# A change to a kernel

A Trainium2 kernel in raw Bass. Each change is traced through the code before it is run; then its result is given, and at the end why.

## The inputs

From the reference program:

~~~python
D_MODEL = 1024
BATCH = 1
SEQ = 1024
DEPTH = 2
DEC_BATCH = 1
DEC_SEQ = 64
PAST_LEN = 512
CHUNK = 64
QBLK = 128
N_A = DEPTH // 2
N_B = DEPTH - N_A
H_A = 8
DK_A = 64
DV_A = 2 * DK_A
QA = H_A * 2 * DK_A
H_B = 16
KV_B = 4
G_B = H_B // KV_B
DH_B = 64
D_FF = 2816
CONV_W = 3
PLE_DIM = 256
N_BUCKETS = 32
MAX_DIST = 128
EPS = 1e-6
NEG = -1e30
kernel_name = "yoco_diffattn_fox_stream_step"
_drawn_inputs = setup_inputs
def setup_inputs(seed: int = 0) -> dict:
    key = jax.random.key(seed)
    ks = jax.random.split(key, 32)
    def nrm(k, shape, scale):
        return jax.random.normal(k, shape, jnp.float32) * scale
    D = D_MODEL
    return {
        'x_prompt': nrm(ks[0], (BATCH, SEQ, D), 1.0),
        'x_sample': nrm(ks[1], (DEC_BATCH, DEC_SEQ, D), 1.0),
        'p_prompt': nrm(ks[2], (DEPTH, BATCH, SEQ, PLE_DIM), 1.0),
        'p_sample': nrm(ks[3], (DEPTH, DEC_BATCH, DEC_SEQ, PLE_DIM), 1.0),
        'cache_a_k': nrm(ks[4], (N_A, DEC_BATCH, H_A, PAST_LEN, 2 * DK_A), 1.0),
        'cache_a_v': nrm(ks[5], (N_A, DEC_BATCH, H_A, PAST_LEN, DV_A), 1.0),
        'cache_b_k': nrm(ks[6], (DEC_BATCH, KV_B, PAST_LEN, DH_B), 1.0),
        'cache_b_v': nrm(ks[7], (DEC_BATCH, KV_B, PAST_LEN, DH_B), 1.0),
        'cache_b_logf': jax.nn.log_sigmoid(nrm(ks[8], (DEC_BATCH, H_B, PAST_LEN), 1.0) + 2.0),
        'state_ffn_conv': nrm(ks[9], (DEPTH, DEC_BATCH, CONV_W - 1, 2 * D_FF), 1.0),
        'attn_norm': 1.0 + nrm(ks[10], (DEPTH, D), 0.01),
        'w_qkv_a': nrm(ks[11], (N_A, D, 3 * QA), D ** -0.5),
        'lambda_qk': nrm(ks[12], (N_A, 4, DK_A), 0.1),
        'subln_a': 1.0 + nrm(ks[13], (N_A, DV_A), 0.01),
        'w_o_a': nrm(ks[14], (N_A, H_A * DV_A, D), (H_A * DV_A) ** -0.5),
        'rel_bias': nrm(ks[15], (N_BUCKETS, H_A), 0.5),
        'kv_norm': 1.0 + nrm(ks[16], (D,), 0.01),
        'w_kvf_b': nrm(ks[17], (D, 2 * KV_B * DH_B + H_B), D ** -0.5),
        'b_f': 2.0 + nrm(ks[18], (H_B,), 0.1),
        'w_q_b': nrm(ks[19], (N_B, D, H_B * DH_B), D ** -0.5),
        'w_o_b': nrm(ks[20], (N_B, H_B * DH_B, D), (H_B * DH_B) ** -0.5),
        'ffn_norm': 1.0 + nrm(ks[21], (DEPTH, D), 0.01),
        'w_ffn_in': nrm(ks[22], (DEPTH, D, 2 * D_FF), D ** -0.5),
        'ffn_conv_w': nrm(ks[23], (DEPTH, CONV_W, 2 * D_FF), CONV_W ** -0.5),
        'ffn_conv_b': nrm(ks[24], (DEPTH, 2 * D_FF), 0.01),
        'w_ffn_out': nrm(ks[25], (DEPTH, D_FF, D), D_FF ** -0.5),
        'ple_norm': 1.0 + nrm(ks[26], (DEPTH, D), 0.01),
        'w_ple_gate': nrm(ks[27], (DEPTH, D, D), D ** -0.5),
        'w_ple_proj': nrm(ks[28], (DEPTH, PLE_DIM, D), PLE_DIM ** -0.5),
        'final_norm': 1.0 + nrm(ks[29], (D,), 0.01),
    }
def setup_inputs(seed=0):
    import zlib
    import numpy as np
    out = dict(_drawn_inputs(seed))
    spreads = {}
    factors = {'cache_b_logf': 28.199,
     'attn_norm': 4.536,
     'subln_a': 7.956,
     'kv_norm': 23.065,
     'ffn_norm': 5.054,
     'ffn_conv_b': 7.19,
     'ple_norm': 64.0,
     'final_norm': 34.438,
     'cache_a_k': 8.0,
     'cache_a_v': 8.0,
     'cache_b_k': 3.498,
     'cache_b_v': 5.118,
     'b_f': 3.295}
    for name, (base, spread) in spreads.items():
        noise = np.random.default_rng([zlib.crc32(name.encode()), seed]).standard_normal(out[name].shape)
        drawn = base * np.exp(spread * noise) if base else spread * noise
        out[name] = __import__('jax').numpy.asarray(drawn.astype(out[name].dtype))
    for name, factor in factors.items():
        out[name] = (out[name] * factor).astype(out[name].dtype)
    return out
~~~

## The kernel

This version passes the check below. Parts that the changes do not touch are left out, as marked.

~~~python
from contextlib import ExitStack
import numpy as np
import concourse.bass as bass
from concourse import mybir
F32 = mybir.dt.float32
F32R = mybir.dt.float32r
ALU = mybir.AluOpType
ACT = mybir.ActivationFunctionType
AX = mybir.AxisListType
P = 128
D = 1024
KT = D // P
TP, TS = 1024, 64
T = TP + TS
# ... lines 15 to 27 left out
RELW = 384
CHUNK = 1024
# ... lines 30 to 70 left out
    kind, s = AT_STEP[t]
    head = h + (t >= 6)
    return (kind, head, s) if head < HA else None
def job_number(kind, h, s):
    if h == 0 and s == 0:
        return "KQV".index(kind)
    n = AT_STEP.index((kind, s))
    return 3 + 9 * (h - (n >= 6)) + n
# ... lines 79 to 82 left out
    kind, s = TOKENS[t]
# ... lines 84 to 131 left out
def program(nc, x_prompt, x_sample, p_prompt, p_sample, cache_a_k, cache_a_v, cache_b_k, cache_b_v,
# ... lines 133 to 138 left out
    with ctx:
        base = (nc.sbuf_base + 63) // 64 * 64
        names = [0]
        def place(word, shape, dt=F32):
            names[0] += 1
            return nc.alloc_sbuf_tensor_at(f"t{names[0]}", shape, dt, offset=base + 4 * word).ap()
        X0, H0, W0 = 0, KT * T, 3 * KT * T
# ... lines 146 to 152 left out
        ident = place(C0, [P, P])
        ident_r = place(C0 + 128, [P, P], F32R)
        mean_w = place(C0 + 256, [P, P])
# ... lines 156 to 158 left out
        causal_r = place(C0 + 1152, [P, P], F32R)
# ... lines 160 to 168 left out
        lsum = small[:, 22:24]
        lexp = small[:, 24:26]
        zero = small[:, 26:27]
        eps_col = small[:, 27:28]
        eps_mean = small[:, 28:29]
        one = small[:, 29:30]
        pick = small[:, 32:48]
        S0 = C0 + 1600
        rows_in = place(S0, [P, 7, P])
        rel_in = place(S0 + 896, [32, 8])
        rel_wide = place(S0 + 904, [32, 8, P])
        onehot = place(S0 + 1928, [32, RELW])
        causal_in = place(S0 + 2312, [P, P])
        lam_in = place(S0 + 2440, [P, 256])
        lam_prod = place(S0 + 2696, [P, 128])
# ... lines 184 to 189 stand in the diff
        hn = [place(N0 + 384 * s, [P, 384]) for s in range(5)]
        hn_late = [place(N0 + 2048 + 384 * s, [P, 384]) for s in range(3)]
        rstd = place(N0 + 3 * T, [P, T])
# ... lines 193 to 203 left out
        k_raw = place(S0 + 8064, [P, 384])
        v_raw = place(S0 + 8448, [P, 384])
        kc_raw = place(S0 + 8832, [P, 4, P])
# ... lines 207 to 212 stand in the diff
        oa_high = [place(N0 + 2048 + T + 384 * s, [P, 384], F32R) for s in range(2)]
        osq = place(N0 + 3904, [P, P])
        qkv_hi = [place(W0 + 2 * CHUNK * kind, [P, CHUNK], F32R) for kind in range(3)]
        qkv_lo = [place(W0 + 2 * CHUNK * kind + CHUNK, [P, CHUNK], F32R) for kind in range(3)]
# ... lines 217 to 248 left out
        kk_lo = place(N0, [P, NK], F32R)
        ck_raw = place(N0 + 1600, [P, 4, P])
        lcat = place(N0 + 2 * T, [16, PAST + TS])
        yb = place(H0, [P, KT, T])
        ytok = [place(S0 + 1024 * s, [P, D]) for s in range(4)]
        assert 4 * max(N0 + 4 * T, S0 + 17152 + 2 * T) + base <= nc.sbuf_usable_end, (
            4 * (N0 + 4 * T) + base, nc.sbuf_usable_end)
        ps = ctx.enter_context(nc.psum_tensor("ps", [P, 8, 512], F32))
        psf = ps[:, :, :].rearrange("p a b -> p (a b)")
        rel_dram = nc.dram_tensor("rel_rows_dram", [P, 8, RELW], F32, kind="Internal")
# ... lines 259 to 266 left out
        def sem(name):
            return ctx.enter_context(nc.semaphore(name))
        rows_loaded, consts_loaded = sem("rows_loaded"), sem("consts_loaded")
# ... lines 270 to 277 stand in the diff
        sq_done, acc_done, mean_done, rstd_done = sem("sq_done"), sem("acc_done"), sem("mean_done"), sem("rstd_done")
# ... lines 279 to 286 stand in the diff
        k_stored, v_stored = [sem(f"k_stored{s}") for s in range(3)], [sem(f"v_stored{s}") for s in range(3)]
        oa_round, oa_split = sem("oa_round"), sem("oa_split")
# ... lines 289 to 314 left out
        ln_done, oln_done = sem("ln_done"), sem("oln_done")
# ... lines 316 to 319 left out
        NORMS = [G_ATTN, G_FFN, G_PLE, None, G_FFN + 8, G_PLE + 8, G_FIN]
# ... lines 321 to 333 left out
        def _(sp):
            for src, r in ((attn_norm, G_ATTN), (ffn_norm, G_FFN), (ple_norm, G_PLE)):
                sp.dma_start(rows_in[r:r + 16, 0, :], src.rearrange("l (k p) -> (l k) p", p=P)).then_inc(rows_loaded, 16)
            for src, r in ((kv_norm, G_KV), (final_norm, G_FIN)):
                sp.dma_start(rows_in[r:r + 8, 0, :], src.rearrange("(k p) -> k p", p=P)).then_inc(rows_loaded, 16)
            for l in range(2):
                w_rows = ffn_conv_w[l].rearrange("j (n p) -> (j n) p", p=P)
                sp.dma_start(rows_in[0:88, 1 + 3 * l, :], w_rows[0:88, :]).then_inc(rows_loaded, 16)
                sp.dma_start(rows_in[0:44, 2 + 3 * l, :], w_rows[88:132, :]).then_inc(rows_loaded, 16)
                sp.dma_start(rows_in[44:88, 2 + 3 * l, :], ffn_conv_b[l].rearrange("(n p) -> n p", p=P)).then_inc(rows_loaded, 16)
                sp.dma_start(rows_in[0:88, 3 + 3 * l, :],
                             state_ffn_conv[l, 0].rearrange("r (n p) -> (r n) p", p=P)).then_inc(rows_loaded, 16)
            def load_chunk(c, i, per, dst, src):
                if not (isinstance(i, int) and i == 0 and c < 2):
                    sp.wait_ge(w_split, reg(i, per, c - 1))
                sp.dma_start(dst, src).then_inc(w_loaded[c % 2], 16)
            def columns_chunk(c, i, per, w, n0, n=P):
                dst = w_raw[c % 2][:, :].rearrange("p (k n) -> p k n", n=P)[:, :, 0:n]
                load_chunk(c, i, per, dst, w.rearrange("(k p) n -> p k n", p=P)[:, :, bass.ds(n0, n)])
            def rows_chunk(c, i, per, w, r0, half):
                dst = w_raw[c % 2][:, :].rearrange("p (k n) -> p k n", n=512)
# ... lines 355 to 366 stand in the diff
                sp.dma_start(kc_raw, head_rows(cache_a_k[0, 0], h, slice(0, 4))).then_inc(kc_loaded, 16)
            def load_cached_values(h):
# ... lines 369 to 371 left out
            def load_bias(h):
# ... lines 373 to 376 left out
                sp.dma_start(bias[h % 2], skewed(rel_dram, h)).then_inc(bias_loaded, 16)
# ... lines 378 to 394 left out
            def load_output_a(s):
                a, w = SEGS[s]
                sp.wait_ge(job_done, job_number("V", 7, s) + 1)
# ... lines 398 to 400 left out
                    sp.dma_start(h_lo[:, h0:h1, a:a + w].bitcast(F32), oal_dram[:, h0:h1, a:a + w]).then_inc(oa_loaded[s], 16)
            for kind in range(3):
# ... lines 403 to 408 stand in the diff
            qkv_chunk(0, 1)
            for h in range(HA):
# ... lines 411 to 429 left out
                else:
                    sp.wait_ge(job_done, job_number("K", 7, 2) + 1)
# ... lines 432 to 567 left out
        def _(pool):
# ... lines 569 to 585 left out
            def round_up(c, i=0, per=0):
                slot = c % 2
                by_act = sum(f_chunks - 1 for f in (f0, f1) if c > f)
                pool.tensor_tensor(w_hi[slot], w_raw[slot], zero.broadcast_to([P, CHUNK]), ALU.add).then_inc(w_high, 1)
                pool.wait_ge(w_high, reg(i, per, c + 1 - by_act))
            def take_rest(c):
                slot = c % 2
                pool.tensor_tensor(w_lo[slot][:, :], w_raw[slot][:, :], w_hi[slot][:, :].bitcast(F32),
                                   ALU.subtract).then_inc(w_split, 1)
            def weigh(c, gain):
# ... lines 596 to 598 left out
                rows = w_raw[slot].rearrange("p (k n) -> p k n", n=P)
                pool.tensor_tensor(rows, rows, gains[:, gain:gain + KT].unsqueeze(2).broadcast_to([P, KT, P]),
                                   ALU.mult).then_inc(w_gained, 1)
                pool.wait_ge(w_gained, c - at["K"][0] + 1)
            def splits(first, end, ffn=None):
                pairs = (end - first) // 2
                with pool.Fori(0, pairs) as i:
                    split(first, i, 2, ffn)
                    split(first + 1, i, 2, ffn)
                if (end - first) % 2:
# ... lines 609 to 621 stand in the diff
                pool.wait_ge(k_rawed, 3 * h + s + 1)
                pool.tensor_tensor(k_lo[:, a:a + w], k_raw[:, 0:w], k_hi[:, a:a + w].bitcast(F32), ALU.subtract).then_inc(k_low, 1)
            def mask_bias(h):
                pool.wait_ge(bias_loaded, 16 * (h + 1))
                pool.memset(bias[h % 2][0:64, 192:256], NEG).then_inc(bias_masked, 1)
            def split_output_a(h, s):
# ... lines 628 to 634 left out
                else:
                    pool.wait_ge(job_done, 72)
                    hi, lo = h_hi[:, 7, a:a + w], h_lo[:, 7, a:a + w]
# ... lines 638 to 643 stand in the diff
            keys_rest(0, 0)
            for n in range(TILES_A + 4):
                h, t = divmod(n, 9)
# ... lines 647 to 743 left out
        def _(pe):
# ... lines 745 to 763 left out
            def row_jobs(c, i, per, hi, lo, freed, jobs_before, always=False, ready=None, banks=4):
                for half in range(2):
                    slot = (c + half) % 2
                    pe.wait_ge(w_split, reg(i, per, c + half + 1))
                    for n in range(4):
                        for s, (a, w) in enumerate(SEGS):
                            j = 12 * half + 3 * n + s
# ... lines 771 to 775 left out
                            for k in range(2):
                                cc = 512 * k + 128 * n
                                m = three(out, w_hi[slot][:, cc:cc + 128], w_lo[slot][:, cc:cc + 128],
# ... lines 779 to 814 stand in the diff
                    pe.wait_ge(by, freed)
                for b, src in enumerate(srcs):
                    rows = src.shape[0]
                    m = pe.transpose(ps[:, bank, 128 * b:128 * b + rows], src, ident[0:rows, 0:rows])
# ... lines 819 to 823 left out
            def turn_a(kind, index, srcs):
# ... lines 825 to 827 left out
                else:
                    pe.wait_ge(rel_copied, 8)
                for b, src in enumerate(srcs):
                    m = pe.transpose(ps[:, 4 + i % 2, 128 * b:128 * b + 128], src, ident[:, :])
                m.then_inc(t_done, 1)
            def tokens_a(kind, index):
# ... lines 834 to 837 left out
                raw, rawed = (k_raw, k_rawed) if kind == "K" else (v_raw, v_rawed)
                s = index % 3
                pe.wait_ge(rawed, index + 1)
                turn_a(kind, index, [raw[:, a0 - 384 * s:a0 - 384 * s + 128] for a0, _ in BLOCKS[3 * s:3 * s + 3]])
# ... lines 842 to 848 left out
            def scores_a(n):
# ... lines 850 to 865 left out
                for c0, c1, kh, kl, kc in pieces:
                    for term, (q, k) in enumerate(((q_hi, kh), (q_hi, kl), (q_lo, kh))):
                        for m in range(2):
                            rows = slice(64 * m, 64 * m + 64)
# ... lines 870 to 999 left out
            def queries_b(U, first, end):
                c = cb + U
                for e in range(first, end):
                    s, k = divmod(e, KT)
# ... lines 1004 to 1007 left out
                        pe.wait_ge(qkv_kept, 24 + 3 * U + s)
                    mm = three(ps[:, 7, 0:w], w_hi[c % 2][:, 128 * k:128 * k + 128], w_lo[c % 2][:, 128 * k:128 * k + 128],
# ... lines 1010 to 1016 stand in the diff
                c0 = at[f"F{l}"][0]
                u0, a0 = 3 * NU * l, ADDS[f"F{l}"]
                norm(1 if l == 0 else 4)
# ... lines 1020 to 1038 left out
                for kind in range(2):
                    pe.transpose(ps[0:88, kind, 0:P], tail[:, 88 * kind:88 * kind + 88], ident[:, :]).then_inc(tail_turned, 1)
            def ple(l):
# ... lines 1042 to 1046 left out
                for k in range(2):
                    for s in range(3):
                        j = 3 * k + s
                        for b in range(3):
                            rows = P if 3 * s + b < 8 else TS
# ... lines 1052 to 1140 left out
            norm(6)
            for b, (a0, _) in enumerate(BLOCKS):
                if b % 3 == 0:
                    pe.wait_ge(hn_done, 24 * 6 + KT * (b // 3 + 1))
                for half in range(2):
                    g = 2 * b + half
                    if g >= 4:
                        pe.wait_ge(y_kept_a if half else y_kept_v, b - 1)
                    for k in range(4):
                        m = pe.transpose(ps[:, 4 + g % 4, 128 * k:128 * k + 128], yb[:, 4 * half + k, a0:a0 + 128], ident[:, :])
                    m.then_inc(y_turned, 1)
        @block.scalar
        def _(act):
            def wait_column_job(c, g, i, per_c, per_g, s):
                if s < 2:
                    act.wait_ge(gemm_done, reg(i, per_g, g + s + 1))
# ... lines 1157 to 1163 stand in the diff
            def squares(n, x_sem, x_count, x_step):
                for k in range(KT):
                    act.wait_ge(x_sem, x_count + x_step * (k + 1))
                    square(n, k)
            def root(n, s):
# ... lines 1169 to 1176 stand in the diff
                a, w = SEGS[j // KT]
                act.wait_ge(hn_done, 24 * n + j + 1)
                act.activation(h_hi[:, j % KT, a:a + w], hn[j % 5][:, 0:w], ACT.Copy).then_inc(hh_done, 1)
            def norm_high(n):
                for j in range(24):
                    if j in (0, 2, 5):
# ... lines 1183 to 1215 stand in the diff
                    if j in (0, 2, 5):
                        root(0, (0, 2, 5).index(j))
                    a, w = SEGS[j // KT]
# ... lines 1219 to 1224 stand in the diff
                    i = SLOT_A["P", k]
                    w = 128 * len(blocks)
                    act.wait_ge(t_done, i + 1)
                    if k >= 2:
                        act.wait_ge(pv_done, k - 1)
                    act.activation(aT[:, k % 2, 0:w], ps[:, 4 + i % 2, 0:w], ACT.Copy).then_inc(t_high, 1)
            def exponentials_a(n, m):
                t = n % 9
                w = 128 * (t + 1) if t < 8 else PAST + TS
                col = 2 * (n % 2) + m
                act.wait_ge(max_done, 2 * n + m + 1)
                act.activation(p_a[n % 2][:, m, 0:w], psf[:, 1024 * m:1024 * m + w], ACT.Exp,
                               bias=negmax[:, col:col + 1], accum_out=zsum[:, col:col + 1]).then_inc(exp_done, 1)
            def output_scale(n):
                c, b = 2 * (n % 4), n % 2
                act.wait_ge(o_done, n + 1)
                act.activation(osq, otok[b], ACT.Square, scale=rz[:, c:c + 1], accum_out=ssq[:, b:b + 1]).then_inc(osq_done, 1)
                act.wait_ge(osq_done, n + 1)
                act.activation(orstd[:, b:b + 1], ssq[:, b:b + 1], ACT.Ln, bias=eps_col).then_inc(oln_done, 1)
                act.wait_ge(oln_done, n + 1)
                act.activation(orstd[:, b:b + 1], orstd[:, b:b + 1], ACT.Exp, scale=-0.5).then_inc(orstd_done, 1)
            def job_kept(kind, h, s):
                a, w = SEGS[s]
                j, i = job_number(kind, h, s), 3 * h + s
                src = ps[:, j if j < 3 else 7, 0:w]
                act.wait_ge(job_done, j + 1)
                if kind == "K":
                    act.activation(k_hi[:, a:a + w], src, ACT.Copy).then_inc(k_high, 1)
# ... lines 1253 to 1255 left out
                    act.activation(k_raw[:, 0:w], src, ACT.Copy).then_inc(k_rawed, 1)
                elif kind == "Q":
                    act.activation(q_hi[:, a:a + w], src, ACT.Copy, scale=0.125).then_inc(q_high, 1)
                else:
# ... lines 1260 to 1270 stand in the diff
                act.activation(kc_hi, ps[:, 4 + i % 2, 0:PAST], ACT.Copy).then_inc(kc_high, 1)
            def queries_high(U, s, bank):
# ... lines 1273 to 1277 left out
                for m in range(2):
                    q = act.activation(q_both[0:64, m, a:a + w], ps[64 * m:64 * m + 64, bank, 0:w], ACT.Copy, scale=0.125)
                q.then_inc(q_high, 1)
            def high_b(k):
# ... lines 1282 to 1286 left out
                act.activation(bT_hi[:, k % 2, 0:w], ps[:, 4 + k % 2, 0:w], ACT.Copy).then_inc(t_high, 1)
            def exponentials_b(n, m):
                w, col = width_b(n), 2 * (n % 2) + m
                act.wait_ge(max_done, scored(n, m))
                act.activation(p_b[n % 3][m][:, 0:w], psf[:, 1024 * m:1024 * m + w], ACT.Exp,
                               bias=negmax[:, col:col + 1], accum_out=zsum[:, col:col + 1]).then_inc(exp_done, 1)
            def output_top(n):
# ... lines 1294 to 1297 left out
                act.activation(o_top[r:r + 64, :, :].rearrange("p m q -> p (m q)"), ps[0:64, 6, 0:256], ACT.Copy).then_inc(o_half, 1)
# ... lines 1299 to 1363 left out
            def ple(l, n):
# ... lines 1365 to 1379 left out
                for j in range(24):
                    half = j // 12
# ... lines 1382 to 1473 left out
            for b in range(9):
# ... lines 1475 to 1477 left out
                act.activation(ytok[b % 4][:, 512:1024], ps[:, 4 + (2 * b + 1) % 4, :], ACT.Copy).then_inc(y_kept_a, 1)
                act.wait_ge(y_kept_a, b + 1)
                act.wait_ge(y_kept_v, b + 1)
                dst, rows = (y_p[0, 128 * b:128 * b + 128, :], slice(0, P)) if b < 8 else (y_s[0], slice(64, P))
                act.dma_start(dst, ytok[b % 4][rows, :]).then_inc(y_stored[b % 4], 16)
# ... lines 1483 to 1486 left out
        def _(dve):
# ... lines 1488 to 1492 left out
            def add_rows(c, g, i, per_c, per_g, between=None, banks=4):
                for j in range(24):
                    half = j // 12
                    if j % 12 < 11:
                        dve.wait_ge(gemm_done, reg(i, per_g, g + 11 * half + j % 12 + 1))
                    else:
                        dve.wait_ge(chunk_done, reg(i, per_c, c + half + 1))
                    a, w = SEGS[j % 3]
                    xs = x[:, j // 3, a:a + w]
                    dve.tensor_tensor(xs, xs, ps[:, 8 - banks + j % banks, 0:w], ALU.add).then_inc(add_done, 1)
# ... lines 1503 to 1509 stand in the diff
                dve.tensor_tensor(acc, acc, sq[k % 2], ALU.add).then_inc(acc_done, 1)
            def squares_between(n):
                def between(job):
                    if job % 3 == 1 and job >= 7:
                        add_squares(n, job // 3 - 1)
                return between
            def normalise(n, last=False, segments=(0, 1, 2)):
                st, col = n, NORMS[n]
                def low(j):
                    k, (a, w) = j % KT, SEGS[j // KT]
                    dve.wait_ge(hh_done, 24 * n + j + 1)
                    dve.tensor_tensor(h_lo[:, k, a:a + w], hn[j % 5][:, 0:w], h_hi[:, k, a:a + w].bitcast(F32),
                                      ALU.subtract).then_inc(hl_done, 1)
                for j in range(KT * segments[0], KT * segments[-1] + KT):
                    k, (a, w) = j % KT, SEGS[j // KT]
                    if k == 0:
                        dve.wait_ge(rstd_done, 3 * st + j // KT + 1)
                    if j >= 5 and not last:
                        dve.wait_ge(hl_done, 24 * n + j - 4)
                    dst = yb[:, k, a:a + w] if last else hn[j % 5][:, 0:w]
                    if col is None:
                        dve.tensor_tensor(dst, x[:, k, a:a + w], rstd[:, a:a + w], ALU.mult).then_inc(hn_done, 1)
                    else:
                        dve.scalar_tensor_tensor(dst, x[:, k, a:a + w], gains[:, col + k:col + k + 1], rstd[:, a:a + w],
                                                 ALU.mult, ALU.mult).then_inc(hn_done, 1)
                    if j >= 1 and not last:
                        low(j - 1)
                if not last:
                    low(23)
            def norm(n, last=False):
# ... lines 1540 to 1566 stand in the diff
                    dve.wait_ge(hh_done, j + 1)
                    dve.tensor_tensor(h_lo[:, k, a:a + w], first_hn(j)[:, 0:w], h_hi[:, k, a:a + w].bitcast(F32),
                                      ALU.subtract).then_inc(hl_done, 1)
                for j in steps:
# ... lines 1571 to 1575 left out
                    dve.scalar_tensor_tensor(first_hn(j)[:, 0:w], x[:, k, a:a + w], gains[:, G_ATTN + k:G_ATTN + k + 1],
                                             rstd[:, a:a + w], ALU.mult, ALU.mult).then_inc(hn_done, 1)
# ... lines 1578 to 1581 left out
            dve.tensor_scalar(gsub, sub_in, (1.0 - LAM_INIT) * float(np.sqrt(DVA)), None, ALU.mult).then_inc(setup_v, 1)
            dve.wait_ge(setup_a, 3)
            dve.tensor_tensor(nlam, lexp[:, 1:2], lexp[:, 0:1], ALU.subtract).then_inc(setup_v, 1)
            dve.wait_ge(setup_v, 4)
            dve.tensor_scalar(nlam, nlam, LAM_INIT, None, ALU.subtract).then_inc(setup_v, 1)
            dve.wait_ge(setup_v, 5)
            def biased(n, m):
                h, t = divmod(n, 9)
                width = 128 * (t + 1) if t < 8 else PAST + TS
# ... lines 1591 to 1595 left out
                dve.tensor_tensor(last, last, bias[h % 2][:, 256 - w:256], ALU.add).then_inc(bias_added, 1)
# ... lines 1597 to 1633 left out
            def tokens_kept(kind, index):
                i = SLOT_A[kind, index]
                src = ps[:, 4 + i % 2, :]
# ... lines 1637 to 1641 left out
                dst, stored, kept = (ktok, k_stored, ktok_kept) if kind == "K" else (v_a, v_stored, v_kept)
# ... lines 1643 to 1722 left out
            def ffn(l):
# ... lines 1724 to 1732 left out
                def filter_step(q, i, j, step):
                    unit = u0 + 4 * j[1] + q
                    ub, dst = ubuf[q % 2], (cg, cv)[q % 2]
# ... lines 1736 to 1775 left out
                def last_tile(i, j):
                    def between(job):
                        if job in (1, 3, 5, 7):
                            filter_step(3, i, j, job // 2)
                        elif job in (9, 11):
# ... lines 1781 to 1793 left out
                add_squares(2 + 3 * l, KT - 1)
            def ple(l, n):
                c0, g0 = at[f"P{l}"]
                for k in range(2):
                    for s, (a, w) in enumerate(SEGS):
                        dve.wait_ge(p_high, 6 * l + 3 * k + s + 1)
                        dve.tensor_tensor(act_lo[:, k, a:a + w], ps[:, 3 * k + s, 0:w],
# ... lines 1801 to 1807 stand in the diff
                            j = reg(i, 6, 24 * l + 3 * q + s + 1)
                            pn = pj[:, bass.ds(reg(i, 2, q), 1), a:a + w].rearrange("p a w -> p (a w)")
                            xn = x[:, bass.ds(reg(i, 2, q), 1), a:a + w].rearrange("p a w -> p (a w)")
                            dve.wait_ge(gate_done, j)
                            dve.tensor_tensor(pn, pn, gate[:, s, 0:w], ALU.mult).then_inc(gated_pj, 1)
                            dve.wait_ge(gated_pj, j)
                            dve.tensor_tensor(xn, xn, pn, ALU.add).then_inc(ple_added, 1)
                        if not first:
                            dve.wait_ge(sq_done, reg(i, 2, 8 * st + q))
                            dve.wait_ge(acc_done, reg(i, 2, 7 * st + q - 2))
                            dve.tensor_tensor(acc, acc, sq[(q + 1) % 2], ALU.add).then_inc(acc_done, 1)
# ... lines 1819 to 1821 left out
                add_squares(n + 1, KT - 1)
# ... lines 1823 to 1826 left out
            for s, (a, w) in enumerate(SEGS):
                wait_column_job(ck, gk, 0, 0, 0, s)
                dve.tensor_scalar(fb[0][:, a:a + w], ps[0:16, s, 0:w], bf_col, None, ALU.add).then_inc(kvf_kept, 1)
# ... lines 1830 to 1833 left out
            def keys_low(n):
                dve.wait_ge(kk_high, 3 * n + 2)
                for d, k0, w in ((0, 0, TP), (TP, TP + PAST, TS)):
# ... lines 1837 to 1958 left out
def shape_constants():
# ... lines 1960 to 1963 left out
    onehot = (np.arange(32)[:, None] == bucket[None, :]).astype(np.float32)
# ... lines 1965 to 1982 left out
~~~

## The check

Each version is built for the chip and then run in the instruction-level simulator with its race detector on. The run must end, and the outputs must be finite and agree with the reference within bounds. A version can fail by a data race, a semaphore race, a deadlock, NaN or inf, wrong values, a read of memory that it has not written, or a refusal by the build. The simulator fills memory that was never written with NaN and refuses most reads of bytes that still belong to an earlier tile. The race detector takes semaphore waits and drains, with what follows from them, as order. Queue order serves between TensorE's matmuls and transposes, except in the row-tile case below; on another engine it does not order a compute instruction's write after an earlier compute instruction's read, whatever the distance. It also counts as data races, when nothing orders them, two engines on one PSUM bank and 32-partition quadrant, reads included; two matmuls from different row tiles of one tiling mode into one bank and quadrant; and two Pool instructions in which different Q7 cores both read or both write the same 16 partitions, the cores being counted from each operand's start partition. A wait on an engine's compute instruction covers its earlier compute instructions. Most reads of SBUF or PSUM bytes last written under another tensor's name are refused, padding included.

## Change 1, to the kernel above

~~~diff
--- before.py
+++ after.py
@@ -184,6 +184,8 @@
         sub_in = place(S0 + 2824, [P, 1])
         rel_rows = place(S0 + 2832, [P, 8, RELW])
         xtok = [place(S0 + 9216 + 1024 * s, [P, D]) for s in range(4)]
+        xtok += [place(H0 + KT * T + 1024 * s, [P, D]) for s in range(5)]
+        token_pairs = [place(S0 + 9216 + 2048, [P, 2, D])] + [place(H0 + KT * T + 2048 * s, [P, 2, D]) for s in range(2)]
         N0 = S0 + 14944
         sq = [place(N0 + T * s, [P, T]) for s in range(2)]
         acc = place(N0 + 2 * T, [P, T])
@@ -207,6 +209,9 @@
         bias = [place(S0 + 9344 + 256 * s, [P, 256]) for s in range(2)]
         ktok = place(S0 + 12160, [P, 9, P])
         qkv_raw = place(S0 + 13312, [P, CHUNK])
+        first_raw = [qkv_raw, place(S0 + 5904, [P, CHUNK]), place(S0 + 6928, [P, CHUNK])]
+        sq_block = [place(N0 + 1024 * s, [P, 2, 4, P]) for s in range(2)]
+        sq_half = [place(N0 + 2048 + 512 * s, [P, 4, P]) for s in range(2)]
         p_a = [place(S0 + 10112, [P, 2, 1024]), place(N0, [P, 2, 1024])]
         o_raw = place(N0 + 2048, [P, T])
         o_rest = place(N0 + 2048, [P, T], F32R)
@@ -270,8 +275,9 @@
         rows_turned, rows_kept = sem("rows_turned"), sem("rows_kept")
         rel_widened, rel_made, rel_copied, rel_stored = sem("rel_widened"), sem("rel_made"), sem("rel_copied"), sem("rel_stored")
         setup_v, setup_a, setup_g = sem("setup_v"), sem("setup_a"), sem("setup_g")
-        ident_loaded, tok_loaded = sem("ident_loaded"), [sem(f"tok_loaded{s}") for s in range(4)]
+        ident_loaded, tok_loaded = sem("ident_loaded"), [sem(f"tok_loaded{s}") for s in range(6)]
         x_turned, x_kept = sem("x_turned"), sem("x_kept")
+        first_squared, first_added, first_summed = sem("first_squared"), sem("first_added"), sem("first_summed")
         w_loaded = [sem("w_loaded0"), sem("w_loaded1")]
         w_gained, w_high, w_high_act, w_split = sem("w_gained"), sem("w_high"), sem("w_high_act"), sem("w_split")
         gemm_done, chunk_done = sem("gemm_done"), sem("chunk_done")
@@ -279,8 +285,9 @@
         hn_done, hh_done, hl_done = sem("hn_done"), sem("hh_done"), sem("hl_done")
         q_high, qkv_kept = sem("q_high"), sem("qkv_kept")
         k_high, k_low = sem("k_high"), sem("k_low")
-        qkv_loaded, qkv_round, qkv_split, job_done = sem("qkv_loaded"), sem("qkv_round"), sem("qkv_split"), sem("job_done")
+        qkv_loaded, qkv_split, job_done = sem("qkv_loaded"), sem("qkv_split"), sem("job_done")
         qkv_high = sem("qkv_high")
+        qkv_first = [qkv_loaded, sem("first_queries"), sem("first_values")]
         k_rawed, v_rawed, ktok_kept, v_kept = sem("k_rawed"), sem("v_rawed"), sem("ktok_kept"), sem("v_kept")
         kc_loaded, kc_high, kc_low, vc_loaded = sem("kc_loaded"), sem("kc_high"), sem("kc_low"), sem("vc_loaded")
         bias_loaded, bias_masked, bias_added = sem("bias_loaded"), sem("bias_masked"), sem("bias_added")
@@ -355,12 +362,12 @@
                 src = w.rearrange("(k p) n -> p k n", p=P)[:, bass.ds(r0, 2), 512 * half:512 * half + 512]
                 load_chunk(c, i, per, dst, src)
             def qkv_chunk(kind, h):
-                j = 3 * h + kind
-                if j:
-                    sp.wait_ge(qkv_split, j)
                 n0 = 1024 * (1, 0, 2)[kind] + 128 * h
-                sp.dma_start(qkv_raw[:, :].rearrange("p (k n) -> p k n", n=P),
-                             w_qkv_a[0].rearrange("(k p) n -> p k n", p=P)[:, :, n0:n0 + P]).then_inc(qkv_loaded, 16)
+                raw, loaded = (qkv_raw, qkv_loaded) if h else (first_raw[kind], qkv_first[kind])
+                if h:
+                    sp.wait_ge(qkv_split, 3 * h + kind)
+                sp.dma_start(raw[:, :].rearrange("p (k n) -> p k n", n=P),
+                             w_qkv_a[0].rearrange("(k p) n -> p k n", p=P)[:, :, n0:n0 + P]).then_inc(loaded, 16)
             def load_cached_keys(h):
                 if h:
                     sp.wait_ge(t_done, SLOT_A["C", h - 1] + 1)
@@ -403,6 +410,7 @@
                 qkv_chunk(kind, 0)
             sp.wait_ge(x_kept, 18)
             load_cached_keys(0)
+            sp.wait_ge(qkv_split, 3)
             load_cached_values(0)
             sp.wait_ge(rel_stored, 16)
             load_bias(0)
@@ -609,13 +617,9 @@
                     split(end - 1, ffn=ffn)
             def split_qkv(kind, h):
                 j = 3 * h + kind
-                if h:
-                    pool.wait_ge(qkv_high, j - 2)
-                else:
-                    pool.wait_ge(qkv_loaded, 16 * (j + 1))
-                    pool.tensor_tensor(qkv_hi[kind], qkv_raw, zero.broadcast_to([P, CHUNK]), ALU.add).then_inc(qkv_round, 1)
-                    pool.wait_ge(qkv_round, j + 1)
-                pool.tensor_tensor(qkv_lo[kind], qkv_raw, qkv_hi[kind].bitcast(F32), ALU.subtract).then_inc(qkv_split, 1)
+                raw = qkv_raw if h else first_raw[kind]
+                pool.wait_ge(qkv_high, j + 1)
+                pool.tensor_tensor(qkv_lo[kind], raw, qkv_hi[kind].bitcast(F32), ALU.subtract).then_inc(qkv_split, 1)
             def keys_rest(h, s):
                 a, w = SEGS[s]
                 pool.wait_ge(k_high, 3 * h + s + 1)
@@ -638,6 +642,13 @@
                 pool.tensor_tensor(hi, o_raw[:, a:a + w], zero.broadcast_to([P, w]), ALU.add).then_inc(oa_round, 1)
                 pool.wait_ge(oa_round, j + 1)
                 pool.tensor_tensor(lo, o_raw[:, a:a + w], hi.bitcast(F32), ALU.subtract).then_inc(oa_split, 1)
+            for b in range(9):
+                n = P if b < 8 else TS
+                pool.wait_ge(first_squared, 2 * b + 2)
+                if b >= 2:
+                    pool.wait_ge(first_summed, b - 1)
+                pool.tensor_tensor(sq_half[b % 2][:, :, 0:n], sq_block[b % 2][:, 0, :, 0:n], sq_block[b % 2][:, 1, :, 0:n],
+                                   ALU.add).then_inc(first_added, 1)
             for kind in range(3):
                 split_qkv(kind, 0)
             mask_bias(0)
@@ -779,36 +790,49 @@
                                           hi[:, k, a:a + w], lo[:, k, a:a + w], k == 0, k == 1)
                             m.then_inc(gemm_done if j % 12 < 11 else chunk_done, 1)
             def norm(n):
-                pe.wait_ge(acc_done, 7 * (n + 1))
+                pe.wait_ge(acc_done, 7 * n)
                 for s, (a, w) in enumerate(SEGS):
                     pe.matmul(ps[:, s, 0:w], mean_w[:, :], acc[:, a:a + w], start=True, stop=True).then_inc(mean_done, 1)
+            def first_sums(b):
+                n, s, a = P if b < 8 else TS, b // 3, 128 * (b % 3)
+                if b == 0:
+                    pe.wait_ge(setup_g, 5)
+                    pe.wait_ge(rel_copied, 8)
+                pe.wait_ge(first_added, b + 1)
+                for k in range(4):
+                    m = pe.matmul(ps[:, 4 + s, a:a + n], mean_w[:, :], sq_half[b % 2][:, k, 0:n], start=k == 0, stop=k == 3)
+                m.then_inc(first_summed, 1)
+            pe.wait_ge(consts_loaded, 96)
+            pe.wait_ge(rel_widened, 1)
+            for h in range(8):
+                if h >= 4:
+                    pe.wait_ge(rel_copied, h - 3)
+                pe.matmul(ps[:, 4 + h % 4, 0:RELW], rel_wide[:, h, :], onehot[:, :], start=True, stop=True).then_inc(rel_made, 1)
             pe.wait_ge(ident_loaded, 16)
             for b in range(9):
                 rows = P if b < 8 else TS
-                pe.wait_ge(tok_loaded[b % 4], 16 * (b // 4 + 1))
+                pe.wait_ge(tok_loaded[b if b < 2 else 1 + b // 2], 16)
                 for half in range(2):
                     g = 2 * b + half
                     if g >= 4:
                         pe.wait_ge(x_kept, g - 3)
                     for k in range(4):
                         kk = 4 * half + k
-                        m = pe.transpose(ps[:, g % 4, 128 * k:128 * k + rows], xtok[b % 4][0:rows, 128 * kk:128 * kk + 128],
+                        m = pe.transpose(ps[:, g % 4, 128 * k:128 * k + rows], xtok[b][0:rows, 128 * kk:128 * kk + 128],
                                          ident[0:rows, 0:rows])
                     m.then_inc(x_turned, 1)
+                if b:
+                    first_sums(b - 1)
+            first_sums(8)
             pe.wait_ge(rows_loaded, 13 * 16)
+            pe.wait_ge(x_kept, 18)
             for n in range(7):
-                if n == 4:
-                    pe.wait_ge(x_kept, 18)
+                if n >= 4:
+                    pe.wait_ge(rows_kept, n - 3)
                 r = 64 if n == 0 else 88
-                m = pe.transpose(ps[:, (n + 4) % 8, 0:r], rows_in[0:r, n, :], ident[0:r, 0:r])
+                m = pe.transpose(ps[:, n % 4, 0:r], rows_in[0:r, n, :], ident[0:r, 0:r])
                 m.then_inc(rows_turned, 1)
-            pe.wait_ge(consts_loaded, 96)
-            pe.wait_ge(rel_widened, 1)
             pe.wait_ge(rows_kept, 7)
-            for h in range(8):
-                if h >= 4:
-                    pe.wait_ge(rel_copied, h - 3)
-                pe.matmul(ps[:, 4 + h % 4, 0:RELW], rel_wide[:, h, :], onehot[:, :], start=True, stop=True).then_inc(rel_made, 1)
             pe.wait_ge(setup_g, 5)
             def transposes(srcs, freed, bank, by=t_free):
                 if not (isinstance(freed, int) and freed == 0):
@@ -1010,7 +1034,6 @@
                                h_hi[:, k, a:a + w], h_lo[:, k, a:a + w], k == 0, k == KT - 1)
                     if k == KT - 1:
                         mm.then_inc(gemm_done if s < 2 else chunk_done, 1)
-            norm(0)
             attention_a()
             project_a()
             def ffn(l):
@@ -1157,7 +1180,7 @@
                 else:
                     act.wait_ge(chunk_done, reg(i, per_c, c + 1))
             def square(n, k):
-                st = n
+                st = n - 1
                 if k >= 3:
                     act.wait_ge(acc_done, 7 * st + k - 2)
                 act.activation(acc if k == 0 else sq[k % 2], x[:, k, :], ACT.Square).then_inc(sq_done, 1)
@@ -1169,8 +1192,11 @@
                 a, w = SEGS[s]
                 if s == 0:
                     act.preload_act_table_set("natural_log_exp_and_others")
-                act.wait_ge(mean_done, 3 * n + s + 1)
-                act.activation(rstd[:, a:a + w], ps[:, s, 0:w], ACT.Ln, bias=eps_mean).then_inc(ln_done, 1)
+                if n:
+                    act.wait_ge(mean_done, 3 * (n - 1) + s + 1)
+                else:
+                    act.wait_ge(first_summed, 3 * s + 3)
+                act.activation(rstd[:, a:a + w], ps[:, s if n else 4 + s, 0:w], ACT.Ln, bias=eps_mean).then_inc(ln_done, 1)
                 act.wait_ge(ln_done, 3 * n + s + 1)
                 act.activation(rstd[:, a:a + w], rstd[:, a:a + w], ACT.Exp, scale=-0.5).then_inc(rstd_done, 1)
             def high_step(n, j):
@@ -1183,33 +1209,49 @@
                         root(n, (0, 2, 5).index(j))
                     high_step(n, j)
             def load_tokens(b):
-                rows, src = (P, x_prompt[0, 128 * b:128 * b + 128, :]) if b < 8 else (TS, x_sample[0])
-                act.dma_start(xtok[b % 4][0:rows, :], src).then_inc(tok_loaded[b % 4], 16)
+                if b < 2:
+                    act.dma_start(xtok[b], x_prompt[0, 128 * b:128 * b + 128, :]).then_inc(tok_loaded[b], 16)
+                elif b < 8:
+                    act.dma_start(token_pairs[b // 2 - 1], x_prompt[0, 128 * b:128 * b + 256, :].rearrange("(a p) d -> p a d", p=P)
+                                  ).then_inc(tok_loaded[1 + b // 2], 16)
+                else:
+                    act.dma_start(xtok[8][0:TS, :], x_sample[0]).then_inc(tok_loaded[5], 16)
             act.dma_start(ident, c_ident).then_inc(ident_loaded, 16)
-            for b in range(4):
-                load_tokens(b)
             act.dma_start(causal_in, c_causal).then_inc(consts_loaded, 16)
             act.dma_start(onehot, c_onehot).then_inc(consts_loaded, 16)
             act.dma_start(rel_in, rel_bias).then_inc(consts_loaded, 16)
             act.dma_start(lam_in, lambda_qk[0].rearrange("a d -> (a d)").partition_broadcast(P)).then_inc(consts_loaded, 16)
             act.dma_start(sub_in, subln_a[0].rearrange("(p a) -> p a", a=1)).then_inc(consts_loaded, 16)
             act.dma_start(bf_col, b_f.rearrange("(p a) -> p a", a=1)).then_inc(consts_loaded, 16)
-            for b in range(4, 9):
-                act.wait_ge(x_turned, 2 * (b - 3))
+            for b in (0, 1, 2, 4, 6, 8):
                 load_tokens(b)
+            act.wait_ge(consts_loaded, 96)
+            act.activation(causal_r, causal_in, ACT.Copy).then_inc(setup_a, 1)
             act.wait_ge(ident_loaded, 16)
-            act.wait_ge(consts_loaded, 96)
             act.activation(ident_r, ident, ACT.Copy).then_inc(setup_a, 1)
-            act.activation(causal_r, causal_in, ACT.Copy).then_inc(setup_a, 1)
-            act.wait_ge(x_kept, 18)
-            for k in range(KT):
-                square(0, k)
-                act.wait_ge(rel_made, k + 1)
-                act.activation(rel_rows[:, k, :], ps[:, 4 + k % 4, 0:RELW], ACT.Copy).then_inc(rel_copied, 1)
+            for h in range(8):
+                act.wait_ge(rel_made, h + 1)
+                act.activation(rel_rows[:, h, :], ps[:, 4 + h % 4, 0:RELW], ACT.Copy).then_inc(rel_copied, 1)
             act.wait_ge(rel_copied, 8)
             act.dma_start(rel_dram.ap(), rel_rows).then_inc(rel_stored, 16)
-            act.wait_ge(setup_v, 2)
-            act.activation(lexp, lsum, ACT.Exp).then_inc(setup_a, 1)
+            for g in range(18):
+                b, half = divmod(g, 2)
+                n = P if b < 8 else TS
+                act.wait_ge(x_kept, g + 1)
+                if b >= 2:
+                    act.wait_ge(first_added, b - 1)
+                act.activation(sq_block[b % 2][:, half, :, 0:n], x[:, 4 * half:4 * half + 4, 128 * b:128 * b + n],
+                               ACT.Square).then_inc(first_squared, 1)
+            def qkv_weights_high(kind, h):
+                j = 3 * h + kind
+                if h:
+                    act.wait_ge(qkv_loaded, 16 * (j - 1))
+                    act.wait_ge(job_done, job_number("KQV"[kind], h - 1, 2) + 1)
+                else:
+                    act.wait_ge(qkv_first[kind], 16)
+                act.activation(qkv_hi[kind], qkv_raw if h else first_raw[kind], ACT.Copy).then_inc(qkv_high, 1)
+            for kind in range(3):
+                qkv_weights_high(kind, 0)
             act.wait_ge(setup_g, 5)
             def first_high(steps):
                 for j in steps:
@@ -1219,6 +1261,8 @@
                     act.wait_ge(hn_done, j + 1)
                     act.activation(h_hi[:, j % KT, a:a + w], first_hn(j)[:, 0:w], ACT.Copy).then_inc(hh_done, 1)
             first_high(range(14))
+            act.wait_ge(setup_v, 2)
+            act.activation(lexp, lsum, ACT.Exp).then_inc(setup_a, 1)
             def probabilities_kept(n):
                 for g, blocks in enumerate(groups_of("A", n % 9)):
                     k = first_turn_a(n) + g
@@ -1260,11 +1304,6 @@
                     if i:
                         act.wait_ge(t_done, SLOT_A["V", i - 1] + 1)
                     act.activation(v_raw[:, 0:w], src, ACT.Copy).then_inc(v_rawed, 1)
-            def qkv_weights_high(kind, h):
-                j = 3 * h + kind
-                act.wait_ge(qkv_loaded, 16 * (j + 1))
-                act.wait_ge(job_done, job_number("KQV"[kind], h - 1, 2) + 1)
-                act.activation(qkv_hi[kind], qkv_raw, ACT.Copy).then_inc(qkv_high, 1)
             def cached_keys_high(h):
                 i = SLOT_A["C", h]
                 act.wait_ge(t_done, i + 1)
@@ -1503,7 +1542,7 @@
                     if between is not None:
                         between(j)
             def add_squares(n, k):
-                st = n
+                st = n - 1
                 dve.wait_ge(sq_done, 8 * st + k + 1)
                 if k >= 2:
                     dve.wait_ge(acc_done, 7 * st + k - 1)
@@ -1540,27 +1579,25 @@
                 for k in range(1, KT):
                     add_squares(n, k)
                 normalise(n, last)
+            dve.wait_ge(consts_loaded, 96)
+            dve.tensor_copy(rel_wide, rel_in.unsqueeze(2).broadcast_to([32, 8, P])).then_inc(rel_widened, 1)
+            lam4 = lam_in.rearrange("p (a b d) -> p a b d", a=2, b=2)
+            dve.tensor_tensor(lam_prod.rearrange("p (a d) -> p a d", a=2), lam4[:, :, 0, :], lam4[:, :, 1, :],
+                              ALU.mult).then_inc(setup_v, 1)
+            dve.wait_ge(setup_v, 1)
+            dve.tensor_reduce(lsum, lam_prod.rearrange("p (a d) -> p a d", a=2), AX.X, ALU.add).then_inc(setup_v, 1)
             for g in range(18):
                 b, half = divmod(g, 2)
                 n = P if b < 8 else TS
                 dve.wait_ge(x_turned, g + 1)
                 dve.tensor_copy(x[:, 4 * half:4 * half + 4, 128 * b:128 * b + n],
                                 ps[:, g % 4, :].rearrange("p (k t) -> p k t", k=4)[:, :, 0:n]).then_inc(x_kept, 1)
-            dve.wait_ge(consts_loaded, 96)
-            dve.tensor_copy(rel_wide, rel_in.unsqueeze(2).broadcast_to([32, 8, P])).then_inc(rel_widened, 1)
             for n in range(7):
                 dve.wait_ge(rows_turned, n + 1)
                 r = 64 if n == 0 else 88
                 l, part = divmod(n - 1, 3)
                 dst = gains[:, 0:64] if n == 0 else conv_c[l][:, 88 * part:88 * part + 88]
-                dve.tensor_copy(dst, ps[:, (n + 4) % 8, 0:r]).then_inc(rows_kept, 1)
-            lam4 = lam_in.rearrange("p (a b d) -> p a b d", a=2, b=2)
-            dve.tensor_tensor(lam_prod.rearrange("p (a d) -> p a d", a=2), lam4[:, :, 0, :], lam4[:, :, 1, :],
-                              ALU.mult).then_inc(setup_v, 1)
-            dve.wait_ge(setup_v, 1)
-            dve.tensor_reduce(lsum, lam_prod.rearrange("p (a d) -> p a d", a=2), AX.X, ALU.add).then_inc(setup_v, 1)
-            for k in range(1, KT):
-                add_squares(0, k)
+                dve.tensor_copy(dst, ps[:, n % 4, 0:r]).then_inc(rows_kept, 1)
             def first_normalised(steps):
                 def low(j):
                     k, (a, w) = j % KT, SEGS[j // KT]
@@ -1801,7 +1838,7 @@
                                           act_hi[:, k, a:a + w].bitcast(F32), ALU.subtract).then_inc(p_low, 1)
                 normalise(n)
                 dve.wait_ge(pj_kept, 24 * (l + 1))
-                st = (n + 1)
+                st = n
                 def sums(i, first=False):
                     for q in range(2):
                         for s, (a, w) in enumerate(SEGS):
~~~

### Trace

1. The hunks, in order.
 - Placements: `xtok` grows by five tiles at H0+KT*T. `token_pairs` adds three [P,2,D] tensors.
 - Placements: `first_raw`, `sq_block`, `sq_half`.
 - Semaphores: `tok_loaded` becomes six, `first_squared/added/summed` are new, `qkv_round` goes, `qkv_first` is added.
 - SP: `qkv_chunk` uses separate buffers for head 0. `load_cached_values(0)` waits `qkv_split` 3.
 - Pool: `split_qkv` always waits `qkv_high`. A loop of nine half sums is added.
 - PE: `norm` counts 7*n. `first_sums` uses banks 4 to 6. The rel matmuls move to the front, row transposes use banks 0 to 3, and `norm(0)` is removed.
 - ACT: `square` has st=n-1. `root(0,s)` reads banks 4+s. Token loads come in pairs, the rel copies move, 18 squares are added, and `qkv_weights_high` covers head 0.
 - DVE: `add_squares` has st=n-1, the setup moves first, and ple `st = n`.

2. Token bytes. `place` makes a new tensor each call: `names[0] += 1` and `alloc_sbuf_tensor_at(f"t{names[0]}", ...)`. `xtok[2]` is at S0+9216+2048 and `xtok[3]` at S0+9216+3072. `token_pairs[0]` is at S0+9216+2048 and covers both. With KT*T = 8704, `xtok[4..7]` start at H0+8704+0, 1024, 2048 and 3072. `token_pairs[1]` and `[2]` start at H0+8704+0 and +2048. The addresses agree.

3. Who writes them, and under what name? `load_tokens(0)` and `(1)` write `xtok[0]` and `xtok[1]`. `load_tokens(2)` takes `b < 8` and writes `token_pairs[0]`; 4 writes `[1]`, 6 writes `[2]`, and 8 writes `xtok[8]`. No printed line writes `xtok[2]` to `xtok[7]` under their own names. PE reads `xtok[b][0:rows, ...]` for every b. Trip b=0 and b=1 are same-name reads. Trip b=2 reads bytes last written under the name of `token_pairs[0]`. The check refuses most reads of bytes last written under another tensor's name. The write comes first (the wait is on `tok_loaded[2]`, 16), so the read certainly meets the other name. The same happens for b=3 to 7.

4. Could this be closed by a view relation? Views elsewhere (`psf`, `.bitcast(F32)`, `rearrange`) derive from one tensor. `token_pairs` is a separate `place` call, not a view of `xtok`, so nothing printed joins the names. Shapes are otherwise right: `rearrange("(a p) d -> p a d", p=P)` puts block b in half 0 and b+1 in half 1. The SBUF side steps partitions in dim 0 only. `tok_loaded[b if b < 2 else 1 + b // 2]` gives 2,2,3,3,4,4,5, matching the increments.

5. Can the run stall before b=2? PE waits `consts_loaded` 96 (six ACT DMAs) and `rel_widened` 1, now DVE's first output. For h=4 it waits `rel_copied` 1. ACT copies after `rel_made` 1, with nothing before it that needs PE. Trip b=1: x transposes, then `first_sums(0)` waits `setup_g` 5, `rel_copied` 8 and `first_added` 1. `first_added` 1 needs `first_squared` 2, hence `x_kept` 2, reached from b=0's transposes. The Pool setup that raises `setup_g` is left out, and no fault is guessed there. PE reaches b=2.

6. The half-sum ring. ACT at b=2 waits `first_added` 1 before rewriting `sq_block[0]`. Pool at b=2 waits `first_summed` 1 before rewriting `sq_half[0]`. PE at b=8 waits `first_added` 8 through `first_sums(7)`, then `first_sums(8)` waits 9. The ranges N0..N0+2047 and N0+2048..3071 are disjoint from each other and below `rstd` at N0+3264. No cycle appears.

7. Does DVE's later `hn[0]` write at N0 race with Pool's read of `sq_block[0]` for b=8? `root(0,0)` alone waits only `first_summed` 3. However, DVE waits `rows_turned` 7, and those transposes follow `first_sums(8)` on PE, after `first_added` 9. A wait on an engine's compute instruction covers its earlier compute instructions and the waits it had passed. That closes both buffers.

8. PSUM. The mean sums write 128-column slices of bank 4+s with `start=k == 0`. By the Trainium skill on PSUM, a start clears the bank's bits but not its data, so finished slices survive. b=0,1,2 fill bank 4 and `first_summed` 3 releases it; b=8 gives 64 columns in bank 6 at 256..319, inside segment 2. ACT's read of bank 4 meets PE's sum writes only in banks 5 and 6. Rel banks 4 to 7 are freed by `rel_copied` 8. Row banks 0 to 3 follow `x_kept` 18.

9. QKV. `first_raw[1]` and `[2]` span S0+5904..7951, after `rel_rows`' end at 5904 and below `k_raw` at 8064. Head 1, kind 0 is load 2 of `qkv_loaded`: 16*(3-1)=32, correct. `load_cached_values(0)` waits `qkv_split` 3. Pool's waits run 1, 2, 3 and then j+1.

10. Norm counters. n=1: `square` waits from 0, `norm(1)` waits `acc_done` 7, `root` waits `mean_done` 1 to 3. For ple, st changes from n+1 to n, consistent with n-1 in `add_squares(n+1, ...)`. `rstd_done` stays 3*n because root 0 still increments it.

11. Weighing: orders and counts hold where printed. The name mismatch in step 3 is met on every schedule, at PE's third token block, early in the run. The forecast is a refused read of `xtok[2]`, whose bytes were written as `token_pairs[0]`.

Verdict before the run: it reads memory that it has not written, or goes out of bounds (chance of passing: 12 in 100).

### Result

The version passed the check. It also gave the right result on a Trainium2 chip.

## Why change 1 passed

A near version failed with a data race:

~~~text
PsumBankConflict: PSUM bank conflict (core 0): Activation READ(ps) and the earlier DVE READ(ps) both use PSUM bank 0, partitions 0-31, and nothing orders them: the earlier instruction is DVE instruction #4 and engine Activation is only synchronized with DVE instructions through #1.
Prior Instruction I-19945 : DVE TensorCopy wait:S[x_turned]>=1 out=[dt.float32@t1_49_set:[[8704, 128], [1088, 4], [1, 128]]] in=[dt.float32@ps_set:[[4096, 128], [1, 512]]]  update:S[x_kept]++1
[cut]
~~~

From that version to this one:

~~~diff
--- before.py
+++ after.py
@@ -817,5 +817,4 @@
                     if g >= 4:
                         pe.wait_ge(x_kept, g - 3)
-                        pe.wait_ge(first_squared, g - 3)
                     for k in range(4):
                         kk = 4 * half + k
@@ -828,5 +827,4 @@
             pe.wait_ge(rows_loaded, 13 * 16)
             pe.wait_ge(x_kept, 18)
-            pe.wait_ge(first_squared, 18)
             for n in range(7):
                 if n >= 4:
@@ -1240,8 +1238,8 @@
                 b, half = divmod(g, 2)
                 n = P if b < 8 else TS
-                act.wait_ge(x_turned, g + 1)
+                act.wait_ge(x_kept, g + 1)
                 if b >= 2:
                     act.wait_ge(first_added, b - 1)
-                act.activation(sq_block[b % 2][:, half, :, 0:n], ps[:, g % 4, :].rearrange("p (k t) -> p k t", k=4)[:, :, 0:n],
+                act.activation(sq_block[b % 2][:, half, :, 0:n], x[:, 4 * half:4 * half + 4, 128 * b:128 * b + n],
                                ACT.Square).then_inc(first_squared, 1)
             def qkv_weights_high(kind, h):
~~~

The place most easily broken is the 18-trip loop in which ACT squares tokens while DVE empties the transpose banks. DVE waits `dve.wait_ge(x_turned, g + 1)` and reads `ps[:, g % 4, :]`. In this version ACT waits `act.wait_ge(x_kept, g + 1)` and reads `x[:, 4 * half:4 * half + 4, ...]`, which is SBUF that DVE has already written, so only DVE reads banks 0 to 3 there.

The near version let ACT wait `x_turned` and read the same bank. Both readers were released by the same PE increment. The message names DVE #4, which is the g=0 copy after three setup instructions, and says ACT knows DVE only through #1, the `rel_wide` copy reached through `rel_made`.

The deciding rule, in the message and in the Trainium skill's PSUM page, is that two engines on one bank and quadrant collide, reads included.

With ACT off those banks, PE needs only `x_kept`: `pe.wait_ge(x_kept, g - 3)` in the loop and `pe.wait_ge(x_kept, 18)` before the row transposes. ACT's later reads of banks 4 to 6 wait `first_summed` 3, 6 and 9, while any PE sums still running are in other banks.

The trace in hindsight. Step 11 went wrong, building on steps 3 and 4. It took the separate names of `token_pairs[0]` and `xtok[2]` ("`token_pairs` is a separate `place` call") as enough for a refusal, and forecast one. The stated rule, which covers most reads, was applied without testing whether this read is one of them. The passing run shows that this DMA and read pair is not refused.

The message prints the operand of `x` as `t1_49_set`. That name appeared only with the result. The printed code could have shown that bytes, shapes and counts matched, which steps 2 and 4 did confirm.

No step asked what ACT's 18 squares read, the riskiest new access. Step 8 covered banks 4 to 7 and the row banks only.

Step 2 matched the addresses of the staging at `H0 + KT * T`, but no step asked when those bytes are next written. There the last PE token read precedes `x_turned` 18, on which DVE waits before it goes on to normalise. The fault the trace named is absent from the passing version.

To carry over. When a change adds a second engine's pass over freshly transposed PSUM data, check whether it reads the bank or the SBUF copy, and whether its wait is on the producer or on the other reader. A mismatch of names between overlapping placements is not by itself a certain refusal: the check refuses most such reads, not all.
